# A change to a kernel

A Trainium2 kernel in raw Bass. Each change is traced through the code before it is run; then its result is given, and at the end why.

## The inputs

From the reference program:

~~~python
D_MODEL = 2048
BATCH = 1
SEQ = 256
DEPTH = 1
CHUNK = 64
ROPE_THETA = 10000.0
NORM_EPS = 1e-6
NEG_INF = -1e30
SWA_WINDOW = 128
SWA_WIN_CHUNKS = SWA_WINDOW // CHUNK
SWA_HEADS = 16
SWA_KV_HEADS = 4
SWA_HEAD_DIM = 64
SWA_WIDTH = SWA_HEADS * SWA_HEAD_DIM
MLA_HEADS = 8
MLA_Q_RANK = 512
MLA_KV_RANK = 512
MLA_NOPE_DIM = 128
MLA_ROPE_DIM = 64
MLA_V_DIM = 128
MLA_QK_DIM = MLA_NOPE_DIM + MLA_ROPE_DIM
MLA_WIDTH = MLA_HEADS * MLA_V_DIM
Q_BLOCK = 128
MIX_WIDTH = SWA_WIDTH + MLA_WIDTH
IN_SIZES = (SWA_WIDTH, SWA_KV_HEADS * SWA_HEAD_DIM, SWA_KV_HEADS * SWA_HEAD_DIM,
            MLA_Q_RANK, MLA_KV_RANK, MLA_ROPE_DIM)
IN_COLS = 1024 + 256 + 256 + 512 + 512 + 64
D_FF = 5632
MAX_OFFSET_CHUNKS = 1024
kernel_name = "hybrid_swa_sink_mla_macaron_layer"
_drawn_inputs = setup_inputs
def setup_inputs(seed: int = 0) -> dict:
    key = jax.random.key(seed)
    ks = jax.random.split(key, 32)
    f32 = jnp.float32
    def w(k, shape, fan_in):
        return jax.random.normal(k, shape, f32) * (fan_in ** -0.5)
    def gain(k, n):
        return 1.0 + 0.05 * jax.random.normal(k, (DEPTH, n), f32)
    x = jax.random.normal(ks[0], (BATCH, SEQ, D_MODEL), f32)
    offsets = jax.random.randint(ks[1], (BATCH, 1), 0, MAX_OFFSET_CHUNKS, dtype=jnp.int32) * CHUNK
    positions = (offsets + jnp.arange(SEQ, dtype=jnp.int32)[None, :]).astype(jnp.int32)
    return {
        "x": x,
        "positions": positions,
        "g_pre_ffn1": gain(ks[2], D_MODEL),
        "w_gate1": w(ks[3], (DEPTH, D_MODEL, D_FF), D_MODEL),
        "w_up1": w(ks[4], (DEPTH, D_MODEL, D_FF), D_MODEL),
        "w_down1": w(ks[5], (DEPTH, D_FF, D_MODEL), D_FF),
        "g_post_ffn1": gain(ks[6], D_MODEL),
        "g_pre_mix": gain(ks[7], D_MODEL),
        "w_in": w(ks[8], (DEPTH, D_MODEL, IN_COLS), D_MODEL),
        "attn_sinks": 0.5 * jax.random.normal(ks[9], (DEPTH, SWA_HEADS), f32),
        "g_q_a": gain(ks[10], MLA_Q_RANK),
        "w_q_b": w(ks[11], (DEPTH, MLA_Q_RANK, MLA_HEADS * MLA_QK_DIM), MLA_Q_RANK),
        "g_kv_a": gain(ks[12], MLA_KV_RANK),
        "w_kv_b": w(ks[13], (DEPTH, MLA_KV_RANK, MLA_HEADS * (MLA_NOPE_DIM + MLA_V_DIM)), MLA_KV_RANK),
        "g_out_a": gain(ks[14], SWA_WIDTH),
        "g_out_b": gain(ks[15], MLA_WIDTH),
        "w_out": w(ks[16], (DEPTH, MIX_WIDTH, D_MODEL), MIX_WIDTH),
        "g_post_mix": gain(ks[17], D_MODEL),
        "g_pre_ffn2": gain(ks[18], D_MODEL),
        "w_gate2": w(ks[19], (DEPTH, D_MODEL, D_FF), D_MODEL),
        "w_up2": w(ks[20], (DEPTH, D_MODEL, D_FF), D_MODEL),
        "w_down2": w(ks[21], (DEPTH, D_FF, D_MODEL), D_FF),
        "g_post_ffn2": gain(ks[22], D_MODEL),
        "g_final": gain(ks[23], D_MODEL),
    }
def setup_inputs(seed=0):
    import zlib
    import numpy as np
    out = dict(_drawn_inputs(seed))
    spreads = {}
    factors = {'attn_sinks': 8.0, 'g_post_ffn2': 3.582}
    for name, (base, spread) in spreads.items():
        noise = np.random.default_rng([zlib.crc32(name.encode()), seed]).standard_normal(out[name].shape)
        drawn = base * np.exp(spread * noise) if base else spread * noise
        out[name] = __import__('jax').numpy.asarray(drawn.astype(out[name].dtype))
    for name, factor in factors.items():
        out[name] = (out[name] * factor).astype(out[name].dtype)
    return out
~~~

## The kernel

This version passes the check below. Parts that the changes do not touch are left out, as marked.

~~~python
from contextlib import ExitStack
import numpy as np
import concourse.bass as bass
from concourse import mybir
F32 = mybir.dt.float32
F32R = mybir.dt.float32r
BF16 = mybir.dt.bfloat16
I32 = mybir.dt.int32
ALU = mybir.AluOpType
ACT = mybir.ActivationFunctionType
AX = mybir.AxisListType
P = 128
D = 2048
# ... lines 14 to 19 left out
COLS = 512
# ... lines 21 to 26 left out
FCH = FF // COLS
DN_UNITS = KF // KT
DCH = D // COLS
# ... lines 30 to 51 left out
def _mix_chunks():
# ... lines 53 to 55 left out
    for i, name in enumerate(names):
        units = 1 if name == "kr" else (RANK // P // KT if name[:2] in ("qb", "kv") and name[-1].isdigit()
                                        else 4 if name[:2] in ("oa", "ob") else UP_UNITS)
        MIX[name] = dict(first=m, units=units, last=m + units - 1, pair=2 * ((i + 1) % 2), number=i)
# ... lines 60 to 65 left out
    ("s2", 41, 42), ("o1", 41, 42), ("s3", 43, 44), ("o2", 43, 44), ("s4", 45, 46), ("o3", 45, 46),
    ("ckv0", 45, 46), ("ckv1", 46, 47), ("s5", 47, 48), ("o4", 47, 48), ("oa0", 48, 49), ("s6", 49, 50),
    ("o5", 49, 50), ("oa1", 50, 51), ("s7", 51, 52), ("o6", 51, 52), ("qn0", 52, 53), ("o7", 53, 54),
    ("oa2", 53, 54), ("qn1", 54, 55), ("oa3", 55, 56), ("qn2", 55, 56), ("qn3", 56, 57), ("kn0", 56, 57),
    ("qr0", 57, 58), ("kn1", 57, 58), ("qr1", 58, 59), ("kn2", 59, 60), ("kn3", 60, 61), ("s8", 62, 63),
    ("s9", 64, 65), ("o8", 64, 65), ("s10", 65, 66), ("s11", 66, 67), ("o9", 66, 67), ("s12", 67, 68),
    ("o10", 67, 68), ("s13", 68, 69), ("o11", 68, 69), ("o12", 69, 70), ("ob0", 69, 70), ("o13", 70, 71),
    ("ob1", 70, 71), ("ob2", 71, 72), ("ob3", 72, 73)]
CUT_GROUPS = [n for n, _, _ in GROUPS if n[:2] in ("cq", "ck", "oa", "ob")]
STEPS = [("swa", s // NT, s % NT) for s in range(KVH * NT)]
STEPS += [("mla", 0, 0), ("mla", 4, 0), ("mla", 0, 1), ("mla", 2, 1), ("mla", 4, 1), ("mla", 6, 1)]
N_SWA = KVH * NT
SCORES_AT = [35, 37, 39, 41, 43, 45, 47, 49, 60, 62, 63, 64, 65, 66]
MAX_AFTER = [m + 1 for m in SCORES_AT]
EXP_AFTER = [m + 1 for m in MAX_AFTER]
def step_shape(s):
    kind, _, t = STEPS[s]
    return (2, 2 * P) if kind == "mla" and t == 1 else (4, P)
PRE = D // P // 2
HID = COLS // P // 2
G_PRE1, G_HID1 = 0, PRE
G_PREM = G_HID1 + HID * FCH
G_MIX = G_PREM + PRE
G_PRE2 = G_MIX + len(GROUPS)
G_HID2 = G_PRE2 + PRE
GROUP = {n: G_MIX + i for i, (n, _, _) in enumerate(GROUPS)}
C_PRE1, C_HID1 = 0, PRE
C_PREM = C_HID1 + HID * FCH
C_MIX = C_PREM + PRE
C_PRE2 = C_MIX + len(CUT_GROUPS)
C_HID2 = C_PRE2 + PRE
CUT = {n: C_MIX + i for i, n in enumerate(CUT_GROUPS)}
ACT_MOVES = {"q0": 12, "q1": 19, "kv": 27, "kr": 28, "qb0": 46, "qb1": 48, "qb2": 50, "kvb0": 52,
             "kvb1": 54, "kvb2": 56, "kvb3": 58, "oa0": 62, "oa1": 66, "oa2": 70, "oa3": 74}
ACT_MOVED = {n: i + 1 for i, n in enumerate(ACT_MOVES)}
# ... lines 101 to 109 stand in the diff
H_GROUPS_AT["h2"], H_MOVED_AFTER["h2"] = H_GROUPS_AT["hm"], H_MOVED_AFTER["hm"]
PRE_GAIN = {"h1": "g_pre_ffn1", "hm": "g_pre_mix", "h2": "g_pre_ffn2"}
ROPED = {"q0": 1, "q1": 2, "ka": 3, "kr": 4, "qb": 5}
def plan_ring():
    bodies = [("up_first", 1, GU_UNITS, 1), ("up", 1, GU_UNITS, FCH - 1), ("down_first", 1, DN_UNITS, 1),
              ("down", 1, DN_UNITS, DCH - 2), ("down_last", 1, DN_UNITS, 1), ("mix", 1, MIX_UNITS, 1)]
    bodies += [(n, 2, u, k) for n, _, u, k in bodies[:5]]
    plan, unit, uses, last, slot = {}, 0, [0] * SLOTS, [None] * SLOTS, 0
    for name, layer, length, times in bodies:
        slots = [(slot + j) % SLOTS for j in range(length)]
        plan[name, layer] = body = dict(n0=unit, length=length, slots=slots, uses=list(uses),
                                        per=[slots.count(s) for s in range(SLOTS)])
        for _ in range(times):
            back = []
            for s in slots:
                back.append(None if last[s] is None else unit - last[s])
                last[s] = unit
                unit += 1
            assert body.setdefault("back", back) == back
        uses = [u + k * times for u, k in zip(uses, body["per"])]
        if name != "down_first":
            slot = (slot + length) % SLOTS
    return plan
def build(nc, x, positions, gains, g_post_ffn1, g_post_mix, g_post_ffn2, g_final, w_gate1, w_up1,
          w_down1, w_gate2, w_up2, w_down2, w_in, w_q_b, w_kv_b, w_out, attn_sinks, inv_freq, out):
    ctx = ExitStack()
    with ctx:
        def sb(name, shape, dt=F32):
            return ctx.enter_context(nc.sbuf_tensor(name, shape, dt))
        def overlay(region, *groups):
            made, widest = {}, 0
            for group in groups:
                with ExitStack() as scope:
                    for name, shape, dt in group:
                        made[name] = scope.enter_context(nc.sbuf_tensor(name, shape, dt))
                widest = max(widest, sum(int(np.prod(s[1:])) * (2 if d == BF16 else 4) for _, s, d in group))
            sb(region, [P, widest // 4])
            return made
        def sem(name):
            return ctx.enter_context(nc.semaphore(name))
        h = sb("h", [P, NT, D])
        w_raw = sb("w_raw", [P, SLOTS, KT * COLS])
        w_hi = sb("w_hi", [P, SLOTS, KT * COLS], F32R)
        w_lo = sb("w_lo", [P, SLOTS, KT * COLS], F32R)
        y = sb("y", [P, NT, D])
        glu = sb("glu", [P, 2, COLS])
# ... lines 156 to 167 left out
                       ("post_gain", [P, D], F32)])
        xT_hi, xT_lo, post_gain, v_mla, final_gain = (
            two[k] for k in ("xT_hi", "xT_lo", "post_gain", "v_mla", "final_gain"))
        one = overlay(
            "region_h",
            [("hT_hi", [P, KF, TOK], F32R), ("hT_lo", [P, KF, TOK], F32R)],
            [("latent", [P, 2, NT, RANK], F32), ("cT_hi", [P, 8, TOK], F32R), ("cT_lo", [P, 8, TOK], F32R),
             ("qaT", [P, QH // 2, TOK], F32), ("kav", [P, NT, 512], F32), ("ka_dup", [P, NT, KVH, 2, HD], F32),
             ("kaT", [P, KVH, TOK], F32), ("v_shift", [P, KVH * HD], F32), ("kr", [P, NT, ROPE_D], F32),
             ("kr_dup", [P, NT, 2, HD], F32), ("krT", [P, TOK], F32), ("q_rope", [P, NT, MH, ROPE_D], F32),
             ("qnT", [P, MH, TOK], F32), ("qrT", [P, MH // 2, TOK], F32), ("knT", [P, MH, TOK], F32),
             ("out_b", [P, NT, 1024], F32), ("pT", [P, 2, 512], F32), ("rope_tmp", [P, 8, HALF], F32),
             ("early", [P, P], BF16), ("late_a", [P, 2, P], BF16), ("late_b", [P, 2 * P], BF16)])
        hT_hi, hT_lo, latent, cT_hi, cT_lo, qaT, kav, ka_dup = (
            one[k] for k in ("hT_hi", "hT_lo", "latent", "cT_hi", "cT_lo", "qaT", "kav", "ka_dup"))
        kaT, v_shift, kr, kr_dup, krT, q_rope, qnT, qrT = (
            one[k] for k in ("kaT", "v_shift", "kr", "kr_dup", "krT", "q_rope", "qnT", "qrT"))
        knT, out_b, pT, rope_tmp, early, late_a, late_b = (
            one[k] for k in ("knT", "out_b", "pT", "rope_tmp", "early", "late_a", "late_b"))
        flat = lambda a: a[:].rearrange("p a b -> p (a b)")
        gain_rows_1 = y[0:GAIN_1, 1, D - P:D]
        gain_rows_2 = glu[0:GAIN_ROWS - GAIN_1, 0, 0:P]
        turn = y[:, 0, 0:512].rearrange("p (i t n) -> p i t n", i=8, t=NT)
        q_raw, q_rot = y[:, :, 0:1024], y[:, :, 1024:2048]
        qb = y[:, :, 0:MH * QKD]
        kn = flat(qaT).rearrange("p (t h n) -> p t h n", t=NT, h=MH)
        out_a = flat(knT).rearrange("p (t n) -> p t n", t=NT)
        mix_gain = latent[:].rearrange("p a t n -> p (a t n)")
        square_a = out_b
        square_b = flat(qnT).rearrange("p (t n) -> p t n", t=NT)
        gained = flat(qnT)
        bank = ctx.enter_context(nc.psum_tensor("bank", [P, 8, 512], F32))
        SSQ_Y, SSQ_H, RS_Y, RS_H = 0, 8, 10, 12
        SSQ_C, RS_C = 14, 18
        SSQ_A, RS_A, SSQ_B, RS_B = 22, 24, 26, 28
        MX, NM, DS, SUM_Y = 32, 36, 40, 44
        SUM, ESK, RD = 60, 76, 92
        raw_loaded = [sem(f"raw_loaded{s}") for s in range(SLOTS)]
        hi_ready, lo_ready, units_used = sem("hi_ready"), sem("lo_ready"), sem("units_used")
        x_loaded = [sem(f"x_loaded{q}") for q in range(4)]
        gains_loaded = [sem("gain_1_loaded"), sem("gain_2_loaded")]
        rope_loaded, sinks_loaded = sem("rope_loaded"), sem("sinks_loaded")
        post_loaded, final_loaded, v_shifted, stored = (
            sem(n) for n in ("post_loaded", "final_loaded", "v_shifted", "stored"))
        ident_ready, gain_turned, gain_ready = (sem(n) for n in ("ident_ready", "gain_turned", "gain_ready"))
        silu_done, glu_done = sem("silu_done"), sem("glu_done")
        group_done, group_hi, group_moved = sem("group_done"), sem("group_hi"), sem("group_moved")
        y_whole, y_squared, y_moved, h_ready, h_squared = (
            sem(n) for n in ("y_whole", "y_squared", "y_moved", "h_ready", "h_squared"))
        rms_ready, dve_step, pool_step = sem("rms_ready"), sem("dve_step"), sem("pool_step")
        turns_ready, table_ready, masks_ready, roped = (
            sem(n) for n in ("turns_ready", "table_ready", "masks_ready", "roped"))
        act_moved, dve_moved, latent_squared = sem("act_moved"), sem("dve_moved"), sem("latent_squared")
        out_ready = [sem(f"out_ready{t}") for t in range(NT)]
        scores_done, max_ready, exp_done, o_squared, h_gained = (
            sem(n) for n in ("scores_done", "max_ready", "exp_done", "o_squared", "h_gained"))
        plan = plan_ring()
        weights = {1: (w_gate1, w_up1, w_down1), 2: (w_gate2, w_up2, w_down2)}
        mix0 = plan["mix", 1]["n0"]
        up0 = {layer: plan["up_first", layer]["n0"] for layer in (1, 2)}
        down0 = {layer: plan["down_first", layer]["n0"] for layer in (1, 2)}
        pre_group = {"h1": G_PRE1, "hm": G_PREM, "h2": G_PRE2}
        pre_cut = {"h1": C_PRE1, "hm": C_PREM, "h2": C_PRE2}
        h_count = {"hm": 0, "h2": PRE, "hf": 2 * PRE}
        h_squares = {"h1": 1, "hm": 2, "h2": 3, "hf": 4}
        hid_group, hid_cut = {1: G_HID1, 2: G_HID2}, {1: C_HID1, 2: C_HID2}
        def group_bank(g):
            return 4 + g % 2
        def columns(w, k0, col):
            return w[k0 * P:(k0 + KT) * P, bass.ds(col, COLS)].rearrange("(k p) n -> p k n", p=P)
        def mix_source(name, u):
            if name == "kr":
                return w_in[:, COL_KR:COL_KR + ROPE_D].rearrange("(k p) n -> p k n", p=P)
            j = int(name[-1]) if name[-1].isdigit() else 0
            at = {"q0": COL_Q, "q1": COL_Q + COLS, "kv": COL_KV, "cq": COL_CQ, "ckv": COL_CKV}
            if name in at:
                return columns(w_in, KT * u, at[name])
            if name[:2] == "qb":
                return columns(w_q_b, KT * u, COLS * j)
            if name[:3] == "kvb":
                return columns(w_kv_b, KT * u, COLS * j)
            return columns(w_out, KT * u + (8 if name[:2] == "ob" else 0), COLS * j)
        block = ctx.enter_context(nc.Block())
        @block.sync
        def _(sp):
            def load(b, j, source, c=0):
                s, back = b["slots"][j], b["back"][j]
                if back is not None:
                    sp.wait_ge(lo_ready, b["length"] * c + b["n0"] + j - back + 1)
                dst = w_raw[:, s, :].rearrange("p (k n) -> p k n", n=source.shape[2])
                sp.dma_start(dst, source).then_inc(raw_loaded[s], 16)
            def load_x(q, first=0, end=COLS):
                cols = slice(COLS * q + first, COLS * q + end)
                sp.dma_start(h[:, :, cols], x[:, cols].rearrange("(t p) n -> p t n", p=P)).then_inc(x_loaded[q], 16)
            def load_gain(i):
                g, n = gains[i]
                at = GAIN_AT[GAINS[i][0]]
                dst = gain_rows_1 if i == 0 else gain_rows_2[at - GAIN_1:at - GAIN_1 + n, :]
                sp.dma_start(dst, g.rearrange("(k p) -> k p", p=P)).then_inc(gains_loaded[min(i, 1)], 16)
            load_x(0, 0, 2 * P)
            load_gain(0)
            load_x(0, 2 * P, COLS)
            for layer in (1, 2):
                w_gate, w_up, w_down = weights[layer]
                def load_gate_up(b, col, c=0):
                    for j in range(GU_UNITS):
                        load(b, j, columns(w_gate if j < UP_UNITS else w_up, KT * (j % UP_UNITS), col), c)
                        if b["n0"] == 0 and j < 3:
                            load_x(j + 1)
                        if b["n0"] == 0 and 3 <= j < 3 + len(gains) - 1:
                            load_gain(j - 2)
                load_gate_up(plan["up_first", layer], 0)
                if layer == 1:
                    with nc.allow_non_contiguous_dma(reason="256 positions"):
                        sp.dma_start(pos_i[:], positions.rearrange("(t p) -> p t", p=P)).then_inc(rope_loaded, 16)
                    sp.dma_start(freq[:], inv_freq.partition_broadcast(P)).then_inc(rope_loaded, 16)
                    sp.dma_start(sinks[:], attn_sinks.partition_broadcast(P)).then_inc(sinks_loaded, 16)
                with sp.Fori(0, FCH - 1) as c:
                    load_gate_up(plan["up", layer], COLS * c + COLS, c)
                for j in range(DN_UNITS):
                    load(plan["down_first", layer], j, columns(w_down, KT * j, 0))
                    if j == 4:
                        sp.wait_ge(units_used, down0[layer])
                        post = g_post_ffn1 if layer == 1 else g_post_ffn2
                        sp.dma_start(post_gain[:], post.partition_broadcast(P)).then_inc(post_loaded, 16)
                        if layer == 2:
                            sp.dma_start(final_gain[:], g_final.partition_broadcast(P)).then_inc(final_loaded, 16)
                with sp.Fori(0, DCH - 2) as c:
                    for j in range(DN_UNITS):
                        load(plan["down", layer], j, columns(w_down, KT * j, COLS * c + COLS), c)
                for j in range(DN_UNITS):
                    load(plan["down_last", layer], j, columns(w_down, KT * j, D - COLS))
                if layer == 2:
                    break
                for name, chunk in MIX.items():
                    for u in range(chunk["units"]):
                        m = chunk["first"] + u
                        load(plan["mix", 1], m, mix_source(name, u))
                        if m == 34:
                            sp.wait_ge(act_moved, ACT_MOVED["kv"])
                            sp.dma_start(v_shift[0:CHUNK, :], kav[CHUNK:P, 0, 256:512]).then_inc(v_shifted, 16)
                            sp.dma_start(v_shift[CHUNK:P, :], kav[0:CHUNK, 1, 256:512]).then_inc(v_shifted, 16)
                        if m == 72:
                            sp.wait_ge(group_done, GROUP["ckv1"] + 1)
                            sp.wait_ge(latent_squared, 2)
                            sp.dma_start(mix_gain, g_post_mix.partition_broadcast(P)).then_inc(post_loaded, 16)
            for half in range(2):
                for t in range(NT):
                    cols = slice(D // 2 * half, D // 2 * (half + 1))
                    sp.wait_ge(out_ready[t], 2 * half + 2)
                    sp.dma_start(out[t * P:(t + 1) * P, cols], y[:, t, cols]).then_inc(stored, 16)
            sp.wait_ge(stored, 16 * 2 * NT)
        @block.scalar
        def _(act):
            def cut_hi(b, j, c=0):
                s, back = b["slots"][j], b["back"][j]
                act.wait_ge(raw_loaded[s], 16 * b["per"][s] * c + 16 * (b["uses"][s] + j // SLOTS + 1))
                if back is not None:
                    act.wait_ge(units_used, b["length"] * c + b["n0"] + j - back + 1)
                nc.scalar.activation(w_hi[:, s, :], w_raw[:, s, :], ACT.Copy).then_inc(hi_ready, 1)
            def group_to_hi(g, dst, g0):
                act.wait_ge(group_done, g + 1)
                for k in range(2):
                    last = nc.scalar.activation(dst[:, k, :], bank[:, group_bank(g), TOK * k:TOK * (k + 1)],
                                                ACT.Copy, scale=gain[:, g0 + k:g0 + k + 1])
                last.then_inc(group_hi, 1)
            def head_to_xT_hi(what, g):
                act.wait_ge(group_done, pre_group[what] + g + 1)
                for i in range(4):
                    k, at = 4 * (g % 2) + i, GAIN_AT[PRE_GAIN[what]] + 4 * (g % 2) + i
                    last = nc.scalar.activation(xT_hi[:, k, P * (g // 2):P * (g // 2 + 1)],
                                                bank[:, group_bank(pre_group[what] + g), P * i:P * (i + 1)],
                                                ACT.Copy, scale=gain[:, at:at + 1])
                last.then_inc(group_hi, 1)
            def begin_phase(what, b, square):
                cut_hi(b, 0)
                cut_hi(b, 1)
                square(0)
                cut_hi(b, 2)
                square(1)
                head_to_xT_hi(what, 0)
                head_to_xT_hi(what, 1)
                cut_hi(b, 3)
                head_to_xT_hi(what, 2)
                head_to_xT_hi(what, 3)
            def h_to_xT_hi(what, g):
                group_to_hi(pre_group[what] + g, xT_hi[:, 2 * g:2 * g + 2, :], GAIN_AT[PRE_GAIN[what]] + 2 * g)
            def square_h(what, t):
                if what == "h1":
                    for q in range(4):
                        act.wait_ge(x_loaded[q], 16 if q else 32)
                else:
                    act.wait_ge(h_ready, h_count[what] + PRE)
                last = nc.scalar.activation(y[:, t, :], h[:, t, :], ACT.Square,
                                            accum_out=stat[:, SSQ_H + t:SSQ_H + t + 1])
                if t == NT - 1:
                    last.then_inc(h_squared, 1)
            def silu(layer, c):
                act.wait_ge(units_used, GU_UNITS * c + up0[layer] + UP_UNITS)
                for t in range(NT):
                    last = nc.scalar.activation(glu[:, t, :], bank[:, t, :], ACT.Silu,
                                                scale=stat[:, RS_H + t:RS_H + t + 1])
                last.then_inc(silu_done, 1)
            def hidden_hi(layer, c):
                for g in range(HID):
                    act.wait_ge(group_done, HID * c + hid_group[layer] + g + 1)
                    src = bank[:, group_bank(hid_group[layer] + g), :].rearrange("p (k t) -> p k t", k=2)
                    nc.scalar.activation(hT_hi[:, bass.ds(4 * c + 2 * g, 2), :], src, ACT.Copy).then_inc(group_hi, 1)
            def square_y(layer, c, ts=range(NT)):
                for t in ts:
                    if t == 0:
                        act.wait_ge(y_whole, c + 2 * DCH * (layer - 1) + 1)
                    else:
                        act.wait_ge(units_used, DN_UNITS * c + down0[layer] + DN_UNITS)
                    nc.scalar.activation(glu[:, t, :], bank[:, t, :], ACT.Square,
                                         accum_out=stat[:, bass.ds(SSQ_Y + 4 * t + c, 1)]).then_inc(y_squared, 1)
            def square_mix(i, ts=range(NT)):
                for t in ts:
                    act.wait_ge(dve_moved, DVE_MOVED[f"ob{i}"] - NT + t + 1)
                    nc.scalar.activation(pT[:, t, :], glu[:, t, :], ACT.Square,
                                         accum_out=stat[:, SSQ_Y + 4 * t + i:SSQ_Y + 4 * t + i + 1]).then_inc(y_squared, 1)
            def ffn(layer):
                b = plan["up_first", layer]
                if layer == 1:
                    act.wait_ge(gain_ready, 1)
                    h_to_xT_hi("h1", 0)
                else:
                    begin_phase("h2", b, lambda t: square_mix(DCH - 1, [t]))
                for j in range(0 if layer == 1 else HEAD, GU_UNITS):
                    cut_hi(b, j)
                    for g in H_MOVED_AFTER[f"h{layer}"].get(j, ()):
# ... lines 399 to 458 left out
            begin_phase("hm", b, lambda t: square_y(1, DCH - 1, [t]))
            for j in range(HEAD, MIX_UNITS):
                cut_hi(b, j)
                for g in H_MOVED_AFTER["hm"].get(j, ()):
                    h_to_xT_hi("hm", g)
                if j in H_SQUARED_AFTER:
                    square_h("hm", H_SQUARED_AFTER[j])
                for name, after in ACT_MOVES.items():
# ... lines 467 to 469 left out
                    if name in ("q0", "q1"):
                        move(name, lambda t: [(q_raw[:, t, COLS * i:COLS * (i + 1)], 0, COLS)], RS_H, "hm")
                    elif name == "kv":
                        move(name, lambda t: [(kav[:, t, :], 0, COLS)], RS_H, "hm")
# ... lines 474 to 477 left out
                    elif name[:2] == "qb":
                        move(name, lambda t: [(qb[:, t, COLS * i:COLS * (i + 1)], 0, COLS)], RS_C, "cq")
# ... lines 480 to 484 left out
                    else:
                        if i == 0:
                            act.wait_ge(group_done, GROUP["qr1"] + 1)
                        move(name, lambda t: [(y[:, t, COLS * i:COLS * (i + 1)], 0, COLS)], RS_A, "a")
# ... lines 489 to 530 left out
            for q in range(4):
                act.wait_ge(h_ready, h_count["hf"] + 2 * q + 2)
                for t in range(NT):
                    cols = slice(COLS * q, COLS * (q + 1))
                    last = nc.scalar.activation(y[:, t, cols], h[:, t, cols], ACT.Square,
# ... lines 536 to 539 left out
            for q in range(4):
                cols = slice(COLS * q, COLS * (q + 1))
                nc.scalar.activation(y[:, 1, cols], gained[:, cols], ACT.Copy,
                                     scale=stat[:, RS_H + 1:RS_H + 2]).then_inc(out_ready[1], 1)
        @block.vector
        def _(dve):
# ... lines 546 to 565 left out
            def h_to_xT_lo(what, g):
                ks = slice(2 * g, 2 * g + 2)
# ... lines 568 to 613 left out
            def y_times_gain(layer, c):
                dve.wait_ge(post_loaded, 16 if layer == 1 else 48)
                cols = bass.ds(COLS * c, COLS)
                for t in range(NT):
                    dve.wait_ge(y_squared, NT * c + 2 * NT * DCH * (layer - 1) + t + 1)
                    nc.vector.tensor_tensor(y[:, t, cols], bank[:, t, :], post_gain[:, cols],
                                            ALU.mult).then_inc(y_moved, 1)
            def step_of_h(what, ts, parts=(0, 1, 2)):
                squares, factor = {"hm": (NT * DCH, 0.5), "h2": (2 * NT * DCH, 1.0), "hf": (3 * NT * DCH, 0.5)}[what]
# ... lines 623 to 636 left out
                if 2 in parts:
                    name = {"hm": f"y1_{t0}", "h2": f"ym_{t0}", "hf": "y2"}[what]
                    dve.wait_ge(rms_ready, RMS[name])
            def update_head(g):
                t, cols = g // 2, slice(4 * P * (g % 2), 4 * P * (g % 2 + 1))
                nc.vector.scalar_tensor_tensor(out=h[:, t, cols], in0=y[:, t, cols], scalar=stat[:, RS_Y + t:RS_Y + t + 1],
                                               in1=h[:, t, cols], op0=ALU.mult, op1=ALU.add).then_inc(h_ready, 1)
            def head_to_xT_lo(what, g):
                dve.wait_ge(group_hi, pre_cut[what] + g + 1)
                tok = slice(P * (g // 2), P * (g // 2 + 1))
# ... lines 647 to 674 left out
            def update_h(g, groups=1):
                cols = slice(2 * P * g, 2 * P * (g + groups))
                for t in range(NT):
                    last = nc.vector.scalar_tensor_tensor(
                        out=h[:, t, cols], in0=y[:, t, cols], scalar=stat[:, RS_Y + t:RS_Y + t + 1],
                        in1=h[:, t, cols], op0=ALU.mult, op1=ALU.add)
                last.then_inc(h_ready, groups)
            def move_mix(i, ts=range(NT)):
# ... lines 683 to 687 left out
                cols = slice(COLS * i, COLS * (i + 1))
                for t in ts:
                    if t == NT - 1:
                        dve.wait_ge(units_used, mix0 + MIX[f"ob{i}"]["last"] + 1)
                    nc.vector.scalar_tensor_tensor(
                        out=glu[:, t, :], in0=bank[:, MIX[f"ob{i}"]["pair"] + t, :],
                        scalar=stat[:, RS_B + t:RS_B + t + 1], in1=y[:, t, cols],
                        op0=ALU.mult, op1=ALU.add).then_inc(dve_moved, 1)
            def gain_mix(i):
                cols = slice(COLS * i, COLS * (i + 1))
                dve.wait_ge(post_loaded, 32)
                dve.wait_ge(dve_moved, DVE_MOVED[f"ob{i}"])
                for t in range(NT):
                    last = nc.vector.tensor_tensor(y[:, t, cols], glu[:, t, :], mix_gain[:, cols], ALU.mult)
                link(last)
            def h_group_and_lo(what, g):
                if g == 6:
                    if what == "hm":
# ... lines 706 to 712 left out
            def ffn(layer):
                b = plan["up_first", layer]
                if layer == 1:
# ... lines 716 to 718 left out
                    h_to_xT_lo("h1", 0)
                else:
                    begin_phase("h2", b)
                for j in range(0 if layer == 1 else HEAD, GU_UNITS):
                    cut_lo(b, j)
                    for g in H_MOVED_AFTER[f"h{layer}"].get(j, ()):
                        if layer == 2:
                            h_group_and_lo("h2", g)
                        else:
                            h_to_xT_lo("h1", g)
# ... lines 729 to 803 left out
            def move_group(name):
                g = GROUP[name]
                i = int(name[-1]) if name[-1].isdigit() else 0
                if name in CUT:
# ... lines 808 to 811 left out
                    ks = slice(k0 + 2 * i, k0 + 2 * i + 2)
# ... lines 813 to 833 left out
            begin_phase("hm", b)
            for j in range(HEAD, MIX_UNITS):
                cut_lo(b, j)
                for g in H_MOVED_AFTER["hm"].get(j, ()):
                    h_group_and_lo("hm", g)
                if j in RMS_PARTS:
                    rms_of_h("hm", RMS_PARTS[j])
# ... lines 841 to 880 left out
            for q in range(4):
                cols = slice(COLS * q, COLS * (q + 1))
                nc.vector.scalar_tensor_tensor(out=y[:, 0, cols], in0=h[:, 0, cols], scalar=stat[:, RS_H:RS_H + 1],
                                               in1=final_gain[:, cols], op0=ALU.mult, op1=ALU.mult).then_inc(out_ready[0], 1)
        @block.gpsimd
        def _(pool):
# ... lines 887 to 947 left out
            for i in range(2):
                pool.wait_ge(act_moved, ACT_MOVED[f"q{i}"])
                for t in range(NT):
                    cols = slice(COLS * i, COLS * (i + 1))
                    last = rotate(heads_of(q_raw[:, t, cols], HD), heads_of(q_rot[:, t, cols], HD), t, 8)
# ... lines 953 to 975 left out
            for q in range(4):
                pool.wait_ge(h_ready, h_count["hf"] + 2 * q + 2)
                cols = slice(COLS * q, COLS * (q + 1))
                nc.gpsimd.tensor_tensor(gained[:, cols], h[:, 1, cols], final_gain[:, cols],
                                        ALU.mult).then_inc(h_gained, 1)
        @block.tensor
        def _(pe):
            def half_unit(b, j, t, hi, lo, k0, first, last_one, pair=0, c=0):
                s = b["slots"][j]
                pe.wait_ge(lo_ready, b["length"] * c + b["n0"] + j + 1)
                for k in range(KT):
                    tok = slice(t * P, (t + 1) * P)
                    a_hi, a_lo = hi[:, k0 + k, tok], lo[:, k0 + k, tok]
                    b_hi, b_lo = (w[:, s, k * COLS:(k + 1) * COLS] for w in (w_hi, w_lo))
                    acc = bank[:, pair + t, :]
                    nc.tensor.matmul(acc, a_hi, b_hi, start=first and k == 0, stop=False)
# ... lines 992 to 994 left out
            def unit(b, j, hi, lo, k0, first, last_one, pair=0, c=0, free=None, whole=None):
                for t in range(NT):
                    if free:
                        pe.wait_ge(free[0], free[1] + t)
                    last = half_unit(b, j, t, hi, lo, k0, first, last_one, pair, c)
                    if t == 0 and last_one and whole is not None:
                        last.then_inc(whole, 1)
                last.then_inc(units_used, 1)
            def last_units(b, j, hi, lo, k0, pair=0, c=0):
                for t in range(NT):
                    for i in range(2):
                        last = half_unit(b, j + i, t, hi, lo, k0 + KT * i, False, i == 1, pair, c)
                        if t == NT - 1:
                            last.then_inc(units_used, 1)
                        elif i == 1:
                            last.then_inc(y_whole, 1)
            def begin_phase(what, b, pair):
                groups_before = {(0, 0): (0, 1), (2, 0): (2,), (0, 1): (3,), (1, 1): (4,), (2, 1): (5,)}
                for t in range(NT):
                    for j in range(HEAD):
                        for g in groups_before.get((j, t), ()):
                            h_group(what, g)
                        pe.wait_ge(group_moved, pre_group[what] + 2 * t + j // 2 + 1)
                        last = half_unit(b, j, t, xT_hi, xT_lo, KT * j, j == 0, False, pair)
                        if t == NT - 1:
                            last.then_inc(units_used, 1)
            def rope_key(b, m, pair):
                s = b["slots"][m]
                pe.wait_ge(lo_ready, b["n0"] + m + 1)
                acc = bank[0:ROPE_D, pair, 0:TOK]
                for k in range(KD):
                    b_hi, b_lo = (w[:, s, k * ROPE_D:(k + 1) * ROPE_D] for w in (w_hi, w_lo))
                    nc.tensor.matmul(acc, b_hi, xT_hi[:, k, :], start=k == 0, stop=False)
                    nc.tensor.matmul(acc, b_hi, xT_lo[:, k, :], start=False, stop=False)
                    last = nc.tensor.matmul(acc, b_lo, xT_hi[:, k, :], start=False, stop=k == KD - 1)
                last.then_inc(units_used, 1)
            def transposes(g, source, c=0, per=0, blocks=4):
                if per or g >= 2:
                    pe.wait_ge(group_moved, per * c + g - 1)
                for n in range(blocks):
                    last = nc.tensor.transpose(bank[:, group_bank(g), P * n:P * (n + 1)], source(n // 2, n % 2), ident[:])
                last.then_inc(group_done, 1)
            def h_group(what, g):
                if what == "h1":
                    pe.wait_ge(x_loaded[g // 2], 32 if g == 1 else 16)
                else:
                    pe.wait_ge(h_ready, h_count[what] + g + 1)
                if what != "h1" and g < 4:
                    k0 = 4 * (g % 2)
                    transposes(pre_group[what] + g,
                               lambda i, n: h[:, g // 2, P * (k0 + 2 * i + n):P * (k0 + 2 * i + n + 1)])
                else:
                    transposes(pre_group[what] + g, lambda i, t: h[:, t, P * (2 * g + i):P * (2 * g + i + 1)])
            def hidden_groups(layer, c):
                pe.wait_ge(glu_done, c + FCH * (layer - 1) + 1)
                for g in range(HID):
                    transposes(hid_group[layer] + g, lambda i, t: glu[:, t, P * (2 * g + i):P * (2 * g + i + 1)],
                               c=c, per=HID)
            def before_unit(what, j):
                for g in H_GROUPS_AT[what].get(j, ()):
                    h_group(what, g)
                if j < PRE:
                    pe.wait_ge(group_moved, pre_group[what] + j + 1)
            def ffn(layer):
                b = plan["up_first", layer]
                if layer == 2:
                    begin_phase("h2", b, 0)
                for j in range(0 if layer == 1 else HEAD, GU_UNITS):
                    before_unit(f"h{layer}", j)
                    if layer == 1 and j == 9:
                        n = GAIN_ROWS - GAIN_1
                        pe.wait_ge(gains_loaded[1], 16 * (len(gains) - 1))
                        nc.tensor.transpose(bank[:, 6, 0:n], gain_rows_2, ident[0:n, 0:n]).then_inc(gain_turned, 1)
                    k = j % UP_UNITS
                    unit(b, j, xT_hi, xT_lo, KT * k, k == 0, k == UP_UNITS - 1, pair=2 * (j // UP_UNITS))
                b = plan["up", layer]
                with pe.Fori(0, FCH - 1) as c:
                    pe.wait_ge(silu_done, c + FCH * (layer - 1) + 1)
                    for j in range(GU_UNITS):
                        if j == 3:
                            hidden_groups(layer, c)
                        k = j % UP_UNITS
                        unit(b, j, xT_hi, xT_lo, KT * k, k == 0, k == UP_UNITS - 1, pair=2 * (j // UP_UNITS), c=c)
# ... lines 1078 to 1095 left out
            def scores(s):
# ... lines 1097 to 1101 left out
                if masked:
                    late = late_b[:] if keys == 2 * P else late_a[:].rearrange("p i n -> p (i n)")
                    for e in range(2):
                        rows = slice(HD * e, HD * (e + 1))
                        nc.tensor.matmul(bank[:, 6 + e, 0:keys * heads // 2], early[rows, :], late[rows, :],
                                         start=True, stop=False, skip_group_check=True)
                for i in range(heads):
                    e, n = i % 2, keys * (i // 2)
                    rows, acc, hd = slice(HD * e, HD * (e + 1)), bank[:, 6 + e, n:n + keys], a * (GRP if kind == "swa" else 1) + i
                    if kind == "mla":
                        q = slice(t * P, (t + 1) * P)
# ... lines 1113 to 1123 left out
            def values(s):
# ... lines 1125 to 1128 left out
                for i in range(heads):
                    if kind == "swa":
                        out_o = lambda rows: bank[rows, group_bank(g), HD * i:HD * (i + 1)]
                        v = slice(KVH * HD + HD * a, KVH * HD + HD * (a + 1))
                        if t == 0:
                            last = nc.tensor.matmul(out_o(slice(0, P)), pT[:, s % 2, P * i:P * (i + 1)], kav[:, 0, v],
                                                    start=True, stop=True)
                        else:
                            nc.tensor.matmul(out_o(slice(0, CHUNK)), pT[:, s % 2, P * i:P * i + CHUNK],
                                             v_shift[:, HD * a:HD * (a + 1)], start=True, stop=True)
                            last = nc.tensor.matmul(out_o(slice(CHUNK, P)), pT[:, s % 2, P * i + CHUNK:P * (i + 1)],
# ... lines 1140 to 1190 left out
            def mixer():
# ... lines 1192 to 1195 left out
                begin_phase("hm", b, MIX["q0"]["pair"])
                for name, chunk in MIX.items():
                    for u in range(chunk["units"]):
                        m = chunk["first"] + u
                        if m < HEAD:
                            continue
                        before_unit("hm", m)
                        for g, at, _ in GROUPS:
                            if at == m:
                                mix_group(g)
                        for s, at in enumerate(SCORES_AT):
                            if at == m:
                                if s == 0:
                                    pe.wait_ge(masks_ready, 1)
                                    pe.wait_ge(group_moved, GROUP["ka1"] + 1)
                                if s == 1:
                                    pe.wait_ge(v_shifted, 32)
                                if s >= N_SWA:
                                    pe.wait_ge(group_moved, GROUP["kn1" if s == N_SWA else "kn3"] + 1)
                                scores(s)
                        if u == 0 and chunk["number"] >= 2:
                            pe.wait_ge(*moved[names[chunk["number"] - 2]])
                        if name[:2] == "qb":
                            if u == 0:
                                pe.wait_ge(group_moved, GROUP["cq1"] + 1)
                            hi, lo, k0 = cT_hi, cT_lo, KT * u
                        elif name[:3] == "kvb":
                            if u == 0:
                                pe.wait_ge(group_moved, GROUP["ckv1"] + 1)
                            hi, lo, k0 = cT_hi, cT_lo, 4 + KT * u
                        elif name[:2] in ("oa", "ob"):
                            if name[-1] == "0":
                                pe.wait_ge(group_moved, GROUP[f"{name[:2]}{u}"] + 1)
                            hi, lo, k0 = xT_hi, xT_lo, KT * u + (8 if name[:2] == "ob" else 0)
                        else:
                            hi, lo, k0 = xT_hi, xT_lo, KT * u
                        if name == "kr":
                            rope_key(b, m, chunk["pair"])
                        elif name[:2] == "ob" and u >= chunk["units"] - 2:
                            if u == chunk["units"] - 2:
                                last_units(b, m, hi, lo, k0, pair=chunk["pair"])
# ... lines 1237 to 1242 stand in the diff
            mixer()
            ffn(2)
_INS = ["x", "positions", "g_pre_ffn1", "w_gate1", "w_up1", "w_down1", "g_post_ffn1", "g_pre_mix", "w_in",
        "attn_sinks", "g_q_a", "w_q_b", "g_kv_a", "w_kv_b", "g_out_a", "g_out_b", "w_out", "g_post_mix",
        "g_pre_ffn2", "w_gate2", "w_up2", "w_down2", "g_post_ffn2", "g_final"]
def kernel(**inputs):
    import concourse.bacc as bacc
    from concourse.bass_utils import run_bass_kernel_spmd
    nc = bacc.Bacc("TRN2", target_bir_lowering=False, num_devices=1)
    arrays, ap = {}, {}
    for name in _INS:
        a = np.ascontiguousarray(inputs[name])
        a = a.reshape(a.shape[1:])
        arrays[f"in_{name}"] = a
        ap[name] = nc.dram_tensor(f"in_{name}", a.shape, mybir.dt.from_np(a.dtype), kind="ExternalInput").ap()
    freq = np.power(10000.0, -np.arange(HALF) / HALF).astype(np.float32)
    arrays["inv_freq"] = freq
    inv_freq = nc.dram_tensor("inv_freq", freq.shape, F32, kind="ExternalInput").ap()
    out = nc.dram_tensor("out", (TOK, D), F32, kind="ExternalOutput").ap()
    names = ["x", "positions", "g_post_ffn1", "g_post_mix", "g_post_ffn2", "g_final", "w_gate1", "w_up1", "w_down1",
             "w_gate2", "w_up2", "w_down2", "w_in", "w_q_b", "w_kv_b", "w_out", "attn_sinks"]
    build(nc, gains=[(ap[g], n) for g, n in GAINS], inv_freq=inv_freq, out=out, **{n: ap[n] for n in names})
    r = run_bass_kernel_spmd(nc, [arrays], core_ids=[0])
    return r.results[0]["out"].reshape(1, TOK, D)
~~~

## The check

Each version is built for the chip and then run in the instruction-level simulator with its race detector on. The run must end, and the outputs must be finite and agree with the reference within bounds. A version can fail by a data race, a semaphore race, a deadlock, NaN or inf, wrong values, a read of memory that it has not written, or a refusal by the build. The simulator fills memory that was never written with NaN and refuses most reads of bytes that still belong to an earlier tile.

## Change 1, to the kernel above

~~~diff
--- before.py
+++ after.py
@@ -101,9 +101,9 @@
 DVE_MOVES = {"cq": 36, "ckv": 43, "ob0": 78, "ob1": 82, "ob2": 86}
 DVE_MOVED = {"cq": 1, "ckv": 2, "ob0": 4, "ob1": 6, "ob2": 8, "ob3": 10}
 RMS = {n: i + 1 for i, n in enumerate(["h1", "y1_0", "y1_1", "hm", "cq", "ckv", "a", "b", "ym_0", "ym_1", "h2", "y2", "hf"])}
-H_GROUPS_AT = {"h1": {0: (0, 1), 1: (2,), 2: (3,), 3: (4,), 4: (5,), 5: (6,), 6: (7,)},
+H_GROUPS_AT = {"h1": {0: (1,), 1: (2,), 2: (3,), 3: (4,), 4: (5,), 5: (6,), 6: (7,)},
                "hm": {5: (6,), 6: (7,)}}
-H_MOVED_AFTER = {"h1": {j: (j + 1,) for j in range(7)}, "hm": {4: (4, 5), 5: (6,), 6: (7,)}}
+H_MOVED_AFTER = {"h1": {j: (j,) for j in range(1, 8)}, "hm": {4: (4, 5), 5: (6,), 6: (7,)}}
 HEAD = 4
 H_SQUARED_AFTER = {7: 0, 8: 1}
 RMS_PARTS = {9: (0,), 10: (1,), 11: (2,)}
@@ -1237,6 +1237,7 @@
                         else:
                             unit(b, m, hi, lo, k0, u == 0, u == chunk["units"] - 1, pair=chunk["pair"])
             pe.wait_ge(ident_ready, 1)
+            h_group("h1", 0)
             pe.wait_ge(gains_loaded[0], 16)
             nc.tensor.transpose(bank[:, 7, 0:GAIN_1], gain_rows_1, ident[0:GAIN_1, 0:GAIN_1]).then_inc(gain_turned, 1)
             ffn(1)
~~~

### Trace

1. Hunk one, `H_GROUPS_AT["h1"]`: unit 0 now issues only group 1, where it issued (0, 1). Groups 2 to 7 stay at units 1 to 6. Touches PE order, banks 4 and 5, `group_done`.
 `H_MOVED_AFTER["h1"]`: group j now follows weight cut j for j = 1..7, where group j+1 followed cut j for j = 0..6. Touches the ACT and DVE streams, `group_hi`, `group_moved`, `xT_hi`, `xT_lo`.
 Hunk two: `h_group("h1", 0)` sits between the `ident_ready` wait and the `gains_loaded[0]` wait.

2. Is every group still issued and moved once, in order? PE issues 0 at the top, 1 at unit 0, then 2..7 at units 1..6. ACT and DVE both call the mover for `"h1", 0` ahead of their loops, then take 1..7 from `.get(j, ())`. The loops run over `GU_UNITS`, 16 by 8 gate and 8 up units, so key 7 is reached. That gives eight groups in ascending order on all three engines. `h2` aliases the unchanged `hm` entries.

3. Operands of the early transpose. Group 0 reads `h[:, t, P * (2 * g + i)]`, columns 0 to 255 of both tiles, which is exactly `load_x(0, 0, 2 * P)`. The identity is covered by `pe.wait_ge(ident_ready, 1)`, which stays above the call. Output is bank 4, whose first group this is.

4. Can `x_loaded[0] >= 16` be met by the second half's DMA? Both halves increment that semaphore, and the Trainium skill's DMA page warns that two in-flight DMAs sharing one can pass a threshold early. The wait itself is not new: group 0 already waited for 16. What changed is that `gains_loaded[0] >= 16` no longer precedes it. That gain DMA is a separate transfer with a separate semaphore, issued after the first half; by the same page, its completion proves nothing about the first half's landing or about the second half's increments. So the removed precedence gave no ordering for these bytes. The exposure is equal before and after, and a checker treating the queue as ordered accepts both. Some residual risk remains here. Group 1 waits for 32.

5. Gain path. PE order is now group 0 into bank 4 (`group_done` 1), then the gain transpose into bank 7 (`gain_turned`), then group 1. ACT begins with `act.wait_ge(gain_ready, 1)`, then needs `group_done` 1. Neither PE instruction waits for ACT or DVE: `transposes` waits only for g >= 2. The DVE gain copy needs `gain_turned`, which PE reaches with `ident_ready`, `x_loaded[0]` and `gains_loaded[0]`. No cycle. The copy from bank 7 shares no bank with groups in 4 and 5. The copy's own lines are left out.

6. First trips, by hand. ACT: move 0, cut 0, cut 1, move 1, cut 2, move 2. DVE follows with the lo parts.
 PE unit 0: issue group 1 into bank 5, need `group_moved` 1 and `lo_ready` 1; both come without group 1.
 PE unit 1: group 2 into bank 4 needs `group_moved` 1, so group 0 has left the bank. Then `group_moved` 2 is needed; DVE reaches it after lo cut 1, which needs no unit 1.

7. Middle trip, j = 4. PE issues group 5 into bank 5 after `group_moved` 4, so group 3 is out. Unit 4 needs `group_moved` 5, i.e. group 4, moved after cut 4. Group 4 was issued at unit 3, before that unit's matmuls.
 Could cut 4 wait for unit 4? `cut_hi` waits for `j - back + 1` units, an earlier user of the slot, at least one ring turn back. That unit j - back needs only group j - back, moved after its own cut (group 0 ahead of the loops). The chain descends and ends.

8. Last trips. Unit 6 issues group 7 after `group_moved` 6. Unit 7 needs `group_moved` 8, given after cut 7, which does not need unit 7. Units 8..15 reuse `xT` without group waits, after all eight are moved.
 The first hidden group, g = 8, waits for 7: groups 0..6 are out, and bank 4 last held group 6. g = 9 waits for 8, freeing bank 5.

9. Does the later move disturb buffers? `gain_rows_1` lies in `y[0:16, 1, ...]`, which `square_h` overwrites; ACT passes `gain_ready` before anything in its `ffn(1)`, so the gain transpose has read it. `gain_rows_2` is read at j == 9, unchanged. The ACT and DVE lines after the move loops are left out; the printed part shows nothing depending on group j+1 at cut j.

10. SP loads wait on `lo_ready` of earlier cuts. Cut j now comes before the group j move instead of after it, so loads are released no later in DVE's order. Shapes, space and operand kinds are unchanged.

11. No fault is found. The riskiest access is the early transpose of `h` into bank 4, closed by the `x_loaded[0]` wait for 16 and by `ident_ready`; the shared increment is its weak point and is not new. The forecast is a pass.

Verdict before the run: it passes the check (chance of passing: 92 in 100).

### Result

The version failed with a semaphore race.

~~~text
SemaphoreRace: PE (I-4840) waits for semaphore $107 x_loaded0 >= 16, which can be met by SP (I-52) (incremented it to 16) and also by SP (I-54) (incremented it to 32): on hardware the wait may pass after either.
~~~

## Trying a fix

PE's wait for `x_loaded0 >= 16` can be met by SP I-52, which brings it to 16, or SP I-54, which brings it to 32. These fit `load_x(0, 0, 2 * P)` and `load_x(0, 2 * P, COLS)`, with `load_gain(0)` between. Moving `h_group("h1", 0)` above the `gains_loaded[0]` wait set it off. Step 4 called the exposure unchanged; likely the detector had taken the later gain DMA's completion as proof that the first half was done. Now the second half's increment is ordered neither after this wait nor after the first half's. A repair must tell the halves apart without making group 0 await the gain or the second half. A semaphore for the second half does so; group 1 and `square_h`, which counted to 32, must follow it.

~~~diff
--- before.py
+++ after.py
@@ -205,5 +205,5 @@
         raw_loaded = [sem(f"raw_loaded{s}") for s in range(SLOTS)]
         hi_ready, lo_ready, units_used = sem("hi_ready"), sem("lo_ready"), sem("units_used")
-        x_loaded = [sem(f"x_loaded{q}") for q in range(4)]
+        x_loaded = [sem(f"x_loaded{q}") for q in range(5)]
         gains_loaded = [sem("gain_1_loaded"), sem("gain_2_loaded")]
         rope_loaded, sinks_loaded = sem("rope_loaded"), sem("sinks_loaded")
@@ -259,5 +259,5 @@
             def load_x(q, first=0, end=COLS):
                 cols = slice(COLS * q + first, COLS * q + end)
-                sp.dma_start(h[:, :, cols], x[:, cols].rearrange("(t p) n -> p t n", p=P)).then_inc(x_loaded[q], 16)
+                sp.dma_start(h[:, :, cols], x[:, cols].rearrange("(t p) n -> p t n", p=P)).then_inc(x_loaded[4 if first else q], 16)
             def load_gain(i):
                 g, n = gains[i]
@@ -355,6 +355,6 @@
             def square_h(what, t):
                 if what == "h1":
-                    for q in range(4):
-                        act.wait_ge(x_loaded[q], 16 if q else 32)
+                    for q in range(5):
+                        act.wait_ge(x_loaded[q], 16)
                 else:
                     act.wait_ge(h_ready, h_count[what] + PRE)
@@ -1037,5 +1037,5 @@
             def h_group(what, g):
                 if what == "h1":
-                    pe.wait_ge(x_loaded[g // 2], 32 if g == 1 else 16)
+                    pe.wait_ge(x_loaded[4 if g == 1 else g // 2], 16)
                 else:
                     pe.wait_ge(h_ready, h_count[what] + g + 1)
~~~

Each of the five `x` DMAs now has its own semaphore, raised once by 16, so every wait for 16 has one source. Group 0 waits for columns 0 to 255, group 1 for columns 256 to 511, and `square_h` for all five. One semaphore is added. The risk is a left-out wait for 32 on `x_loaded[0]`, which would now deadlock, or a second fault of the early transpose; neither shows in the printed lines. Chance of passing: 90 in 100.

The patched version passed the check.

The pass confirms that separate semaphores for the two halves of `load_x(0, ...)` close the race, and that no left-out wait for 32 blocks the run. It does not test the likely reading of why the gain wait had satisfied the detector; the patched version was not run on a chip. The patch cures the fault and gives up no overlap: group 0 stays ahead of the gain wait. No hunk was tested alone.

## Why change 1 failed

A wait for at least a count that is not already met by increments the waiter knows to have landed is safe from an equal increment it did not count only if that increment is ordered after the wait or after the counted ones. In the changed version the second half's increment is ordered after neither. Before the change, the one printed wait removed from in front of group 0, on `gains_loaded[0]`, is most likely what satisfied the detector. By the Trainium skill's DMA page, each engine's increment lands only after every earlier write of that engine, and a DMA with 16 rows on both sides, as this gain load has, runs on all 16 engines. The full count of the gain load therefore showed that the first half, issued before it, had landed. Without that wait, increments of the two halves can together make 16 on a chip before the first half has landed, and group 0 can transpose stale `h` columns (not run).

The trace in hindsight. Step 4 found the right pair and semaphore but closed it wrongly: "a checker treating the queue as ordered accepts both". The run refutes that assumption: were the queue's completions ordered, the second half's increment would follow the first half's and the wait would be safe.

"The removed precedence gave no ordering for these bytes" is false, and so is the ground given for it, that the gain DMA's completion "proves nothing about the first half's landing": the page denies this for a later DMA on fewer engines, not for one on all 16. "The exposure is equal before and after" is false for the same reason. The page's warning about a shared semaphore was then treated as residual risk because the wait was not new. Step 11 repeats this by calling the access closed by the very wait that is ambiguous.

The group, bank and `group_moved` counts in steps 2 and 5 to 8 agree with the printed code, and the patched version passes with them unchanged.

To carry over. When a change moves a wait on a semaphore that two in-flight DMAs increment ahead of another wait, check whether that other wait was what fixed which increment could meet it. A threshold below the total of both DMAs does not by itself prove that the first one has landed.
